# A change to a kernel

A Trainium2 kernel in raw Bass. Each change is traced through the code before it is run; then its result is given, and at the end why.

## The inputs

From the reference program:

~~~python
D_MODEL = 1024
BATCH = 1
SEQ = 512
DEPTH = 1
CHUNK = 64
D_MIX = D_MODEL
HEAD_DIM = 64
D_RWKV = D_MIX // 2
D_SB = D_MIX - D_RWKV
H_RWKV = D_RWKV // HEAD_DIM
H_SB = D_SB // HEAD_DIM
DECAY_LORA = 64
ICLR_LORA = 64
GATE_LORA = 128
VRES_LORA = 32
C_RWKV = 3 * D_RWKV + DECAY_LORA + ICLR_LORA + GATE_LORA
C_IN = C_RWKV + 3 * D_SB
SB_BLOCK = 128
N_EXPERTS = 32
TOP_K = 4
D_FF_EXPERT = D_MODEL
SWIGLU_ALPHA = 1.702
SWIGLU_LIMIT = 7.0
MOE_BLOCK = 128
NORM_EPS = 1e-6
GN_EPS = 1e-5 * HEAD_DIM
L2_EPS = 1e-12
CONV_WIDTH_A = D_MODEL // 2
CONV_K = 3
N_HEADS = 8
N_KV_GROUPS = 2
HEADS_PER_GROUP = N_HEADS // N_KV_GROUPS
ATTN_WIDTH = N_HEADS * HEAD_DIM
KV_WIDTH = N_KV_GROUPS * HEAD_DIM
CMP_BLOCK = 32
CMP_STRIDE = 16
SEL_BLOCK = 64
N_SEL = 16
WINDOW = 512
Q_BLOCK = 128
N_NSA_BRANCH = 3
ROPE_THETA = 10000.0
D_FF = 2816
N_MERGE = 2
EPS = 1e-6
NEG = -1e30
FORCE = 1e9
IN_COLS = sum(SPLIT_SIZES)
_drawn_inputs = setup_inputs
def setup_inputs(seed=0):
    out = dict(first_inputs(seed))
    for name, value in second_inputs(seed + 1).items():
        if name != "x":
            out[name + "_2"] = value
    return out
def setup_inputs(seed=0):
    import zlib
    import numpy as np
    out = dict(_drawn_inputs(seed))
    spreads = {}
    factors = {'norm1_g': 4.444,
     'decay_up': 2.854,
     'iclr_a0': 3.349,
     'k_k': 15.176,
     'lnx_w': 29.619,
     'lnx_b': 28.436,
     'q_norm_g': 6.024,
     'k_norm_g': 8.0,
     'sb_out_g': 18.217,
     'router_b': 15.018,
     'exp_b1': 8.0,
     'exp_b2': 25.41,
     'norm1_g_2': 3.165,
     'q_norm_g_2': 34.812,
     'k_norm_g_2': 34.208,
     'cmp_k_pe_2': 23.743,
     'cmp_v_pe_2': 33.072,
     'norm2_g_2': 15.36,
     'ffn_conv_b_2': 22.551,
     'norm2_g': 4.672}
    for name, (base, spread) in spreads.items():
        noise = np.random.default_rng([zlib.crc32(name.encode()), seed]).standard_normal(out[name].shape)
        drawn = base * np.exp(spread * noise) if base else spread * noise
        out[name] = jnp.asarray(drawn.astype(out[name].dtype))
    for name, factor in factors.items():
        out[name] = (out[name] * factor).astype(out[name].dtype)
    return out
~~~

## The kernel

This version passes the check below. Parts that the changes do not touch are left out, as marked.

~~~python
from contextlib import ExitStack
import numpy as np
import concourse.bass as bass
from concourse import mybir
ALU = mybir.AluOpType
ACT = mybir.ActivationFunctionType
AX = mybir.AxisListType
F32 = mybir.dt.float32
I32 = mybir.dt.int32
U32 = mybir.dt.uint32
BF16 = mybir.dt.bfloat16
P = 128
T = 512
D = 1024
KD = D // P
NT = T // P
# ... lines 17 to 25 left out
N_CMP = 31
# ... lines 27 to 39 left out
SG = 32
GROUPS = 3
CAP = GROUPS * SG
MAX_PASS = -(-T // CAP)
# ... lines 44 to 52 left out
    at, out = 0, {}
# ... lines 54 to 58 left out
CONST_AT, CONST_N = offsets(CONST_COLS)
def constants():
# ... lines 61 to 64 left out
    row, col = i[:, None], i[None, :]
# ... lines 66 to 92 left out
    at = CONST_AT["eps"]
# ... lines 94 to 101 left out
        self.at = {k: i for i, k in enumerate(keys)}
# ... lines 103 to 149 left out
    before = [[("gu", KF - 5, 3)] * 2, [("gu", KF - 3, 3)] * 2, [("fd", 0, 7), ("fd", 0, 3)], [("fd", 1, 7), ("fd", 1, 3)]]
# ... lines 151 to 173 left out
def program(nc, a, out):
# ... lines 175 to 194 left out
        two, high, main = (6, 2, 0) if g < GATE_PAIRS else (4, 0, 6)
# ... lines 196 to 216 left out
    with ExitStack() as ctx:
# ... lines 218 to 222 left out
        xT = sb("xT", [P, KD, T])
        hT = sb("hT", [P, KD, T])
# ... lines 225 to 232 left out
        psum = ctx.enter_context(nc.psum_tensor("psum", [P, 8 * T], F32))
        bank = [psum[:, i * T:(i + 1) * T] for i in range(8)]
# ... lines 235 to 237 left out
        def col(name, j=0):
            return vec[:, VEC_AT[name] + j:VEC_AT[name] + j + 1]
        def A(i, n=1):
            return arena[:, i * T:(i + n) * T]
        def R(i, n=1):
            return ring[:, i * T:(i + n) * T]
        ident = const("ident")
        ones = const("ones")
        head_ones = const("head_ones")
        eps = lambda j: cst[:, CONST_AT["eps"] + j:CONST_AT["eps"] + j + 1]
# ... lines 248 to 253 left out
        sq_ready, ss_done, rs_ready, h_ready = (sem(n) for n in ("sq_ready", "ss_done", "rs_ready", "h_ready"))
# ... lines 255 to 280 left out
        rows_ready, mix_mm, sum_ready, choice_chain, passed = (sem(n) for n in (
            "rows_ready", "mix_mm", "sum_ready", "choice_chain", "passed"))
        yr_in = [sem(f"yr_in{t}") for t in range(NT - 1)]
        yr_last = [sem(f"yr_last{r}") for r in range(TOP_K)]
        square2 = A(0, KD).rearrange("p (k t) -> p k t", k=KD)
        SS_BANK = (4, 0, 0, 4)
        moe_chain, pool_turn = sem("moe_chain"), sem("pool_turn")
        cw_in = sem("cw_in")
        x2_ready, sums_ready = sem("x2_ready"), sem("sums_ready")
        scaled_ready = sem("scaled_ready")
# ... lines 291 to 298 left out
        mg_ready, conv_ready, silu_ready, out_sent = (sem(n) for n in ("mg_ready", "conv_ready", "silu_ready", "out_sent"))
        zs = lambda m, n=1: A(m, n)
        q_sb, k_sb = A(14, 4).rearrange("p (c t) -> p c t", c=4), A(18, 4).rearrange("p (c t) -> p c t", c=4)
# ... lines 302 to 308 stand in the diff
        bonus = R(32, 4).rearrange("p (c t) -> p c t", c=4)
        gT = R(36, 4).rearrange("p (c t) -> p c t", c=4)
        aT = R(40, 4).rearrange("p (c t) -> p c t", c=4)
# ... lines 312 to 317 left out
        hflat = hT[:, :, :].rearrange("p k t -> p (k t)")
# ... lines 319 to 352 left out
        h2_d = nc.dram_tensor("h2_rows", (T, D), F32).ap()
        y_d = nc.dram_tensor("expert_rows", ((EXPERTS - 1) * CAP, D), F32).ap()
# ... lines 355 to 385 left out
        MIXED = GROUPS + NT + KD
# ... lines 387 to 463 left out
        before = {}
# ... lines 465 to 559 left out
        def _(sp):
# ... lines 561 to 564 left out
            for (kind, i), s, after in loads:
                if (kind, i) == ("ada", 2):
                    sp.dma_start(xT[:, :, :], a["xT"]).then_inc(x_in, 16)
# ... lines 568 to 616 left out
            passes = sp.value_load(n_pass[0:1, 0:1], min_val=1, max_val=MAX_PASS)
# ... lines 618 to 629 left out
            for r in range(TOP_K):
                sp.wait_ge(yr_last[r], passes * 16)
            for name, _ in chunks2:
# ... lines 633 to 645 left out
                elif name == "wa":
                    sp.dma_start(slot2(name, 4, D), w_a).then_inc(got, 16)
                elif name == "wb":
                    for g in range(2):
                        sp.dma_start(slot2(name, 4, D)[g * HD:(g + 1) * HD], w_b[g]).then_inc(got, 16)
# ... lines 651 to 653 left out
                elif name[0] == "w_o":
                    sp.dma_start(slot2(name, 4, D), w_o[:, 4 * name[1]:4 * name[1] + 4, :]).then_inc(got, 16)
# ... lines 656 to 666 left out
            for q in range(KD // 2):
                tile_evacuated(sp, ("fd", q, 4))
                tile_evacuated(sp, ("fd", q, 5))
                sp.dma_start(o[:, 2 * q + 1, :], xT[:, 2 * q + 1, :]).then_inc(out_sent, 16)
                tile_evacuated(sp, ("fd", q, 3))
                tile_evacuated(sp, ("fd", q, 2))
                sp.dma_start(o[:, 2 * q, :], xT[:, 2 * q, :]).then_inc(out_sent, 16)
            sp.wait_ge(out_sent, 16 * KD)
        @block.gpsimd
        def _(pool):
# ... lines 677 to 680 left out
            passes = pool.value_load(n_pass[0:1, 0:1], min_val=1, max_val=MAX_PASS)
# ... lines 682 to 692 left out
            def store(j, e):
                pool.wait_ge(ye_sb, j * EXPERTS + (e + 2))
                pool.sem_inc(pool_turn, 1)
                for q in range(QT4):
                    dst = y_rows[bass.ds(e, 1)][:, :, :, q * 256:(q + 1) * 256].rearrange("a s i n -> i (a s) n")
                    pool.dma_start(dst, Y[q * SG:(q + 1) * SG]).then_inc(y_out, 16)
# ... lines 699 to 701 left out
            y_rows = y_d.rearrange("(e s i) n -> e s i n", s=GROUPS, i=SG)
            with pool.Fori(0, passes) as j:
# ... lines 704 to 717 left out
                for i in range(NT * TOP_K):
                    if i == 11:
                        pool.wait_ge(mix_mm, j * MIXED + GROUPS)
# ... lines 721 to 728 left out
            pool.wait_ge(x2_ready, 1)
# ... lines 730 to 736 left out
        def _(act):
            chained = [0]
            def link(ins):
                chained[0] += 1
                ins.then_inc(act_chain, 1)
                act.wait_ge(act_chain, chained[0])
# ... lines 743 to 745 left out
                   .then_inc(evac[plan.bank(key)], 1)
            def square(k):
# ... lines 748 to 755 stand in the diff
                    act.activation(hT[:, k, :], hT[:, k, :], ACT.Identity, scale=gain[:, k:k + 1], bias=mod[:, shift + k:shift + k + 1])\
                       .then_inc(h_ready, 1)
# ... lines 758 to 766 left out
            def scaled(m):
                act.wait_ge(filled, plan.at["z", m] + 1)
                act.activation(zs(m), bank[plan.bank(("z", m))][:, :], ACT.Copy, scale=omu[:, m:m + 1]).then_inc(z_scaled, 1)
            def gates(c):
                take(("wag", c, 0), sigw[:, c, :], ACT.Sigmoid, bias=col("decay_w0", c))
                take(("wag", c, 1), aT[:, c, :], ACT.Sigmoid, bias=col("iclr_a0", c))
# ... lines 773 to 800 left out
            for c in range(4):
                if c == 2:
                    scaled(2)
                for k in range(NT):
                    act.activation(E2[:, c, k, :], E1[:, c, k, :], ACT.Exp, scale=DECAY_K, bias=nmids[:, c, k:k + 1])
                    act.activation(E1[:, c, k, :], E1[:, c, k, :], ACT.Exp, scale=-DECAY_K, bias=mids[:, c, k:k + 1]).then_inc(exp_ready, 1)
            act.activation(start_decay, mids, ACT.Exp)
            act.activation(small[:, 32:48], small[:, 0:16], ACT.Exp, scale=-1.0).then_inc(exp_ready, 1)
# ... lines 809 to 811 left out
            act.activation(kkr, bank[b][0:16, :], ACT.Sqrt).then_inc(evac[b], 1)
# ... lines 813 to 819 left out
            act.activation(qkr, bank[b][0:16, :], ACT.Sqrt, scale=eps(2)[0:16], bias=eps(3)[0:16]).then_inc(evac[b], 1)
# ... lines 821 to 849 left out
            for g in range(NT):
                act.wait_ge(inv_mm, 3 * NT + g + 1)
                act.activation(XTF[g][0:HD, :, HD:P], packed(bank[2 * g][0:HD, :]), ACT.Copy, scale=-1.0).then_inc(inv_sb, 1)
            def softplus(h):
# ... lines 854 to 862 left out
                for kt in range(NT):
                    act.activation(sb_e(h, kt), sb_e(h, kt), ACT.Ln, bias=1.0).then_inc(ln_ready, 1)
# ... lines 865 to 870 left out
            def take_y(t):
                act.wait_ge(filled, plan.at["yT", t] + 1)
                src = bank[plan.bank(("yT", t))]
                for c in range(4):
                    ins = act.activation(mixT(c)[:, t * P:(t + 1) * P], src[:, c * P:(c + 1) * P], ACT.Identity,
                                         scale=col("lnx_w", c), bias=col("lnx_b", c))
# ... lines 877 to 879 left out
            for h in range(NH):
                if h == NH - 2:
                    act.wait_ge(var_ready, NT)
                    act.activation(ystd, yvar, ACT.Sqrt, scale=1.0 / HD, bias=eps(1)).then_inc(std_ready, 1)
                    act.preload_act_table_set("natural_log_exp_and_others")
# ... lines 885 to 894 left out
            act.activation(ostd, ovar, ACT.Sqrt, scale=1.0 / HD, bias=eps(0)).then_inc(std_ready, 1)
            for t in range(NT):
                act.wait_ge(filled, plan.at["oT", t] + 1)
                src = bank[plan.bank(("oT", t))]
                for c in range(4):
                    ins = act.activation(mixT(4 + c)[:, t * P:(t + 1) * P], src[:, c * P:(c + 1) * P], ACT.Copy,
                                         scale=col("sb_out_g", c))
# ... lines 902 to 921 left out
            passes = act.value_load(n_pass[0:1, 0:1], min_val=1, max_val=MAX_PASS)
            def load_b1(e):
                rows = a["exp_b1"][0][bass.ds(e, 1), :].rearrange("o (m q x) -> o q m x", q=QT4, x=64)
                for q in range(QT4):
                    act.dma_start(B1_ROWS[q * SG:q * SG + 1].rearrange("p (m x) -> p m x", x=64), rows[:, q]).then_inc(b1_in, 16)
            def expert(j, e):
                it = j * EXPERTS + e
                act.wait_ge(glu_ready, it + 1)
                act.activation(SGM, G, ACT.Sigmoid, scale=1.702).then_inc(sig_ready, 1)
            with act.Fori(0, passes) as j:
# ... lines 932 to 940 left out
                for s in range(GROUPS):
                    act.wait_ge(mix_mm, j * MIXED + (s + 1))
                    act.activation(LAST_AT[s], bank[5 + s][:, :], ACT.Copy).then_inc(last_sb, 1)
# ... lines 944 to 951 stand in the diff
                    f, lo = {1: (0, 0), 6: (0, HALF), 7: (1, HALF), 4: (1, 0)}[n]
                    key = ("qk", g, n)
                    take(key, qk_tile(g, f)[:, lo:lo + HALF], ACT.Copy, bank[plan.bank(key)][:, 0:HALF])
            act.wait_ge(qn_sq, 1)
            act.activation(nmax[:, 0:48], nmax[:, 0:48], ACT.Sqrt, scale=1.0 / HD, bias=eps(0)).then_inc(qn_rt, 1)
# ... lines 957 to 965 left out
            def gate_step(g, n):
                key = ("mh", g, n)
                half = bank[plan.bank(key)][:, 0:HALF]
                low, high = slice(0, HALF), slice(HALF, T)
# ... lines 970 to 991 left out
            for i, (g, n) in enumerate(GATE_PRODUCTS):
                if i == 7:
                    act.wait_ge(kc_sq, 1)
                    act.activation(cstat[0:N_CMP, 0:2], cstat[0:N_CMP, 0:2], ACT.Sqrt, scale=1.0 / HD, bias=eps(0)[0:N_CMP]).then_inc(kc_rt, 1)
# ... lines 996 to 1086 left out
        def _(dve):
            chained = [0]
            def link(ins):
                chained[0] += 1
                ins.then_inc(dve_chain, 1)
                dve.wait_ge(dve_chain, chained[0])
# ... lines 1093 to 1167 left out
            def sum_gate_w(g):
# ... lines 1169 to 1172 left out
                yield
                dve.tensor_tensor(w_sum(g, 2), gate_w(g, 0, 0), gate_w(g, 0, 1), ALU.subtract).then_inc(sums_ready, 1)
                yield
                dve.wait_ge(sums_ready, QK_SUMS + 4 + 4 * g + 1)
                dve.tensor_tensor(w_sum(g, 1), w_sum(g, 0), gate_w(g, 0, 0), ALU.subtract).then_inc(sums_ready, 1)
                yield
                dve.wait_ge(sums_ready, QK_SUMS + 4 + 4 * g + 3)
                dve.tensor_tensor(w_sum(g, 3), gate_w(g, 1, 0), w_sum(g, 1), ALU.subtract).then_inc(sums_ready, 1)
                yield
# ... lines 1182 to 1197 left out
            def add_out(g, n):
# ... lines 1199 to 1204 left out
                x = xT[:, 2 * g + f, t * HALF:(t + 1) * HALF]
# ... lines 1206 to 1213 left out
            def add_step(g, n):
# ... lines 1215 to 1218 left out
                elif n == 3:
                    add_gate(g, 3)
# ... lines 1221 to 1235 stand in the diff
            dve.wait_ge(tables_act, 1)
            dve.tensor_tensor(cond, sigc, vec[:, VEC_AT["c"]:VEC_AT["c"] + KD], ALU.mult).then_inc(tables_dve, 1)
# ... lines 1238 to 1270 left out
            ada(0)
            ada(1)
# ... lines 1273 to 1284 stand in the diff
                dve.scalar_tensor_tensor(out=zs(m)[:, 1:T], in0=bank[b][:, 0:T - 1], scalar=col("shift_mu", m),
                                         in1=zs(m)[:, 1:T], op0=ALU.mult, op1=ALU.add).then_inc(evac[b], 1)
            def key_scale(c):
                tile_evacuated(dve, ("z", 4 + c))
                dve.tensor_scalar(kkT[:, c, :], zs(4 + c), col("k_k", c), None, ALU.mult).then_inc(kk0_ready, 1)
            def key_rate(c):
                tile_evacuated(dve, ("wag", c, 1))
                t = bonus[:, c, :]
                link(dve.tensor_scalar(t, aT[:, c, :], col("k_a", c), omka[:, c:c + 1], ALU.mult, ALU.add))
# ... lines 1294 to 1318 left out
            for c in range(4):
                tile_evacuated(dve, ("wag", c, 0))
                for k in range(NT):
                    ins = dve.tensor_tensor_scan(E1[:, c, k, :], ones, sigw[:, c, k * P:(k + 1) * P], 0.0, ALU.mult, ALU.add)
# ... lines 1323 to 1332 left out
            for c in range(4):
                tile_evacuated(dve, ("z", c))
                dve.scalar_tensor_tensor(out=bonus[:, c, :], in0=zs(c), scalar=col("r_k", c), in1=zs(4 + c),
# ... lines 1336 to 1338 left out
            dve.reciprocal(kkr, kkr).then_inc(inverse_ready, 1)
# ... lines 1340 to 1349 left out
            dve.reciprocal(qkr, qkr).then_inc(inverse_ready, 1)
# ... lines 1351 to 1478 left out
            for h in range(NH):
                for piece, step in pieces_of(h):
# ... lines 1481 to 1487 left out
                    elif h == NH - 2 and piece == "low":
                        dve.wait_ge(std_ready, 1)
                        link(dve.reciprocal(ystd, ystd))
                        for k in range(NT):
                            y = by_head(y_at(k))
                            rs = ystd[:, k * NH:(k + 1) * NH].rearrange("p (c j) -> p c j", j=2)
                            dve.tensor_tensor(y, y, rs[:, :, :, None].to_broadcast([P, 4, 2, HD]), ALU.mult).then_inc(yn_ready, 1)
# ... lines 1495 to 1502 left out
            link(dve.reciprocal(ostd, ostd))
            for t in range(NT):
                o = o_tok[:, t, :].rearrange("p (h d) -> p h d", h=NH)
                dve.tensor_tensor(o, o, ostd[:, t * NH:(t + 1) * NH, None].to_broadcast([P, NH, HD]), ALU.mult).then_inc(on_ready, 1)
            for m in range(KD):
                b = plan.bank(("wo", m))
                dve.wait_ge(filled, plan.at["wo", m] + 1)
                dve.scalar_tensor_tensor(out=xT[:, m, :], in0=bank[b][:, :], scalar=mod[:, 16 + m:17 + m], in1=xT[:, m, :],
# ... lines 1511 to 1519 stand in the diff
            link_evac(dve.tensor_tensor(LG, bank[plan.bank(("lgT",))][:, 0:P].rearrange("p (t e) -> p t e", t=NT),
                                        row("router_b")[:, None, :].to_broadcast([P, NT, EXPERTS]), ALU.add), ("lgT",))
# ... lines 1522 to 1524 left out
            dve.tensor_tensor(TOPG, TOPV[:, :, 0:TOP_K], TOPV[:, :, 0:1].to_broadcast([P, NT, TOP_K]), ALU.subtract).then_inc(top_ready, 1)
# ... lines 1526 to 1529 left out
            every = const("expert")[:, None, :].to_broadcast([P, NT, EXPERTS])
            for r in range(TOP_K):
                ins = dve.tensor_tensor(PICK[r], every, TOPF[:, :, r:r + 1].to_broadcast([P, NT, EXPERTS]), ALU.is_equal)
# ... lines 1533 to 1539 left out
            link(dve.reciprocal(GSUM, GSUM))
            link(dve.tensor_tensor(TOPG, TOPG, GSUM[:, :, None].to_broadcast([P, NT, TOP_K]), ALU.mult))
            for r in range(TOP_K):
                ins = dve.tensor_tensor(PICK[r], PICK[r], TOPG[:, :, r:r + 1].to_broadcast([P, NT, EXPERTS]), ALU.mult)
# ... lines 1544 to 1567 left out
            passes = dve.value_load(n_pass[0:1, 0:1], min_val=1, max_val=MAX_PASS)
# ... lines 1569 to 1572 left out
            def spread_bias():
                dve.stream_shuffle(B1_ALL, B1_ROWS, [0] * SG).then_inc(moe_chain, 1)
            def mark_slots(j, n):
                dve.wait_ge(idx_mm, j * LOOKS + n + 1)
                for t in range(NT):
                    dve.tensor_scalar(OH[:, t, :].rearrange("p (q s) -> p q s", q=QT4), const("iota", SG)[:, None, :].to_broadcast([P, QT4, SG]), SLOT_IN[:, t, bass.ds(n, 1)], None, ALU.is_equal)
                    ins = dve.scalar_tensor_tensor(out=OH_ID[:, t, :, :], in0=const("iota", GROUPS)[:, :, None].to_broadcast([P, GROUPS, 2]),
                                                   scalar=SLOT_GROUP[:, t, bass.ds(n, 1)], op0=ALU.is_equal, op1=ALU.mult,
                                                   in1=token[:, t, None, :].to_broadcast([P, GROUPS, 2]))
                ins.then_inc(oh_ready, 1)
            def split_slots(j):
                dve.tensor_scalar(SLOT_GROUP, POS, float(SG), None, ALU.is_ge).then_inc(choice_chain, 1)
                dve.wait_ge(choice_chain, j * CHOICE_LINKS + 1)
                dve.scalar_tensor_tensor(out=SLOT_GROUP, in0=POS, scalar=2.0 * SG, in1=SLOT_GROUP, op0=ALU.is_ge, op1=ALU.add).then_inc(choice_chain, 1)
                dve.wait_ge(choice_chain, j * CHOICE_LINKS + 2)
                dve.scalar_tensor_tensor(out=SLOT_IN, in0=SLOT_GROUP, scalar=-float(SG), in1=POS, op0=ALU.mult, op1=ALU.add).then_inc(choice_chain, 1)
# ... lines 1589 to 1617 left out
            def turn_activations(j, e):
# ... lines 1619 to 1621 left out
                dve.transpose(aT2.rearrange("p (m c i) -> p m c i", c=2, i=SG), GT).then_inc(aT_sb, 1)
# ... lines 1623 to 1628 left out
            with dve.Fori(0, passes) as j:
# ... lines 1630 to 1671 left out
                for t in range(NT):
                    ins = dve.scalar_tensor_tensor(out=LAST_GATE[:, t, :], in0=const("iota", GROUPS), scalar=SLOT_GROUP[:, t, EXPERTS - 1:EXPERTS],
                                                   in1=GATE[:, t, EXPERTS - 1:EXPERTS].to_broadcast([P, GROUPS]), op0=ALU.is_equal, op1=ALU.mult)
                ins.then_inc(choice_chain, 1)
                dve.wait_ge(choice_chain, j * CHOICE_LINKS + 10)
                for s in range(GROUPS):
                    for t in range(NT):
                        ins = dve.tensor_scalar(LAST_SRC[s][:, t, :].rearrange("p (q i) -> p q i", q=QT4),
                                                const("iota", SG)[:, None, :].to_broadcast([P, QT4, SG]),
# ... lines 1681 to 1697 left out
                for m in range(KD):
                    dve.wait_ge(mix_mm, j * MIXED + (GROUPS + NT + m))
                    dve.scalar_tensor_tensor(out=xT[:, m, :], in0=bank[m][:, :], scalar=mod[:, 40 + m:41 + m], in1=xT[:, m, :],
# ... lines 1701 to 1703 left out
                dve.wait_ge(passed, j + 1)
            dve.sem_inc(x2_ready, 1)
            def sum_qk_w(c):
# ... lines 1707 to 1717 stand in the diff
                dve.wait_ge(sums_ready, 4 + 4 * u + 1)
                dve.tensor_tensor(w_sum(u, 1), w_sum(u, 0), qk_h(u, 0, 0), ALU.subtract).then_inc(sums_ready, 1)
                dve.wait_ge(sums_ready, 4 + 4 * u + 3)
# ... lines 1721 to 1726 left out
                x = qk_tile(g, f)[:, lo:lo + HALF]
                dve.tensor_tensor(x, x, bank[plan.bank(key)][:, 0:HALF], ALU.add).then_inc(evac[plan.bank(key)], 1)
# ... lines 1729 to 1740 stand in the diff
                if i == 14:
                    for t in range(NT):
# ... lines 1743 to 1753 left out
            link(dve.reciprocal(nmax[:, 0:48], nmax[:, 0:48]))
            link(dve.tensor_scalar(stats[:, :, 0:8], stats[:, :, 0:8], HD ** -0.5, None, ALU.mult))
            def rotate(n, x1, x2, o1, o2, t):
# ... lines 1757 to 1759 left out
                if len(shape) == 4:
                    cs = [c[:, None, None, :].to_broadcast(shape) for c in (cos, sin)]
                else:
                    cs = [c[:, None, :].to_broadcast(shape) for c in (cos, sin)]
# ... lines 1764 to 1775 left out
            def add_positions(j, name, key):
                b = plan.bank(key)
                dve.wait_ge(filled, plan.at[key] + 1)
                for half in range(2):
                    at = VEC_AT[name] + half * CMP_STRIDE
                    ins = dve.tensor_tensor(kv_pe[j][half].rearrange("p (n i) -> p n i", i=CMP_STRIDE),
                                            bank[b][:, :].rearrange("p (n i) -> p n i", i=CMP_STRIDE),
                                            vec[:, None, at:at + CMP_STRIDE].to_broadcast([P, T // CMP_STRIDE, CMP_STRIDE]), ALU.add)
                ins.then_inc(evac[b], 1)
            for t in range(NT):
# ... lines 1786 to 1789 left out
                link(dve.tensor_tensor(q, q, stats[:, t, 0:8, None].to_broadcast([P, 8, HD]), ALU.mult))
                link(dve.tensor_tensor(q, q, row("q_norm_g_2")[:, None, :].to_broadcast([P, 8, HD]), ALU.mult))
# ... lines 1792 to 1795 left out
                link(dve.tensor_tensor(k, k, stats[:, t, 8:12].rearrange("p (b g) -> p b g", b=2)[:, :, :, None].to_broadcast([P, 2, 2, HD]), ALU.mult))
                g = row("k_norm_g_2")[:, HD:3 * HD].rearrange("p (b d) -> p b d", b=2)[:, :, None, :].to_broadcast([P, 2, 2, HD])
# ... lines 1798 to 1801 left out
                if t in (1, 2):
                    for _ in sum_gate_w(t - 1):
                        pass
# ... lines 1805 to 1823 left out
            def masked_scores(t):
                sc = hk(crow[t % 2])
                bias = const("cmp_bias")[:, t * 32:t * 32 + N_CMP]
# ... lines 1827 to 1834 left out
                dve.tensor_tensor(sc, sc, cmx[:, :, None].to_broadcast([P, NH, N_CMP]), ALU.subtract).then_inc(cs_ready, 1)
            def gated_weights(t):
# ... lines 1837 to 1843 left out
                dve.tensor_tensor(sc, sc, ok[:, None, :].to_broadcast([P, NH, N_CMP]), ALU.mult).then_inc(cp_ready, 1)
# ... lines 1845 to 1887 left out
            def spread_work():
                product(3)
                yield
                yield from convolve(0)
                for c in range(4):
# ... lines 1893 to 1895 left out
                    yield
                    if c < 3:
                        yield from convolve(c + 1)
                first, second = sum_gate_w(GATE_PAIRS), sum_gate_w(GATE_PAIRS + 1)
                for what in (first, first, 0, first, 1, first, 2, second, 3, 4, second, 5, second, 6, second):
                    if what in range(KD):
                        branch(what)
                    else:
                        next(what)
                    yield
            spread = spread_work()
# ... lines 1907 to 1919 left out
            for p in range(1, PAIRS):
# ... lines 1921 to 1924 left out
                for _ in range(spread_steps(p)):
                    next(spread)
# ... lines 1927 to 1949 left out
            for g, n in GATE_PRODUCTS:
                add_out(g, n)
                if n == 3:
                    if g + 2 < KD // 2:
                        sum_out_w(g + 2)
# ... lines 1955 to 1960 stand in the diff
            gate_low(1)
            up_high(0)
            for m in range(KF):
# ... lines 1964 to 1968 left out
                conv(A(24 + m % 2), A(22 + m % 2), [col("ffn_conv_w_2", KF * j + m) for j in range(3)], col("ffn_conv_b_2", m), conv_ready)
# ... lines 1970 to 2006 left out
            def add_down(q, n):
# ... lines 2008 to 2013 left out
                x = xT[:, 2 * q + f, t * HALF:(t + 1) * HALF]
# ... lines 2015 to 2041 left out
        def _(pe):
            mm = pe.matmul
            def turn(key, parts, rows=P):
                b = plan.bank(key)
                pe.wait_ge(evac[b], plan.turn(key))
                for c, x in enumerate(parts):
                    ins = pe.transpose(bank[b][0:rows, c * P:(c + 1) * P], x, ident)
                ins.then_inc(filled, 1)
            def fill(key, parts, cols=T, tiles_from=None):
# ... lines 2051 to 2053 left out
                dst = bank[b][:, 0:cols]
                for i, (l, r) in enumerate(parts):
                    if tiles_from is not None:
# ... lines 2057 to 2067 stand in the diff
                    ins = mm(bank[5][:, 4 * n + j:4 * n + j + 1], acc[n % 2][:, j * P:(j + 1) * P], ones[:, 0:1], start=True, stop=True)
                ins.then_inc(mod_mm, 1)
            pe.wait_ge(x_in, 32)
            sum_mod(0)
            sum_mod(1)
            for k in range(KD):
# ... lines 2074 to 2079 stand in the diff
            def win(name, width=512):
                at = slot_of["win", name] * MAX_CHUNK
                return ring[:, at:at + KD * width].rearrange("p (k n) -> p k n", k=KD)
            def z_tile(name, j):
# ... lines 2084 to 2086 left out
                fill(("z", WIN[name][1][j]), [(w[:, k, j * P:(j + 1) * P], hT[:, k, :]) for k in range(KD)],
                     tiles_from=0 if (name, j) == ("lora", 0) else None)
            def v_tile(t):
# ... lines 2090 to 2092 left out
                fill(("v", t), [(hT[:, k, t * P:(t + 1) * P], win("sv")[:, k, :]) for k in range(KD)])
            def gates(c):
                cs = slice(c * P, (c + 1) * P)
# ... lines 2096 to 2116 left out
            def turn_tokens(k, j):
                ks = slice(k * P, (k + 1) * P)
# ... lines 2119 to 2297 left out
            def logits(h, new, again):
# ... lines 2299 to 2308 left out
                for kt in (0, 1, 3, 2):
                    if new:
                        ins = mm(sb_logits(kt), k_sb[hp, c, kt * P:(kt + 1) * P], q_sb[hp, c, kt * P:T], start=(kt != 3), stop=True,
                                 skip_group_check=True)
                        if kt == 2:
                            ins.then_inc(l_mm, 1)
                    if again:
                        mm(sb_sums(kt), k_sb[gp, d, kt * P:(kt + 1) * P], q_sb[gp, d, kt * P:T], start=(kt != 3), stop=True,
                           skip_group_check=True)
            def sums(h, kts):
                pe.wait_ge(sp_ready, h * NT + NT)
                for kt in kts:
                    dst = sb_sums(kt)
                    ins = mm(dst, const("neg_tri"), sb_e(h, kt), start=False, stop=True, skip_group_check=True)
                    for k2 in range(kt + 1, NT):
                        ins = mm(dst[:, (k2 - kt) * P:], const("neg_ones"), sb_e(h, k2), start=False, stop=True, skip_group_check=True)
                    ins.then_inc(r_mm, 1)
            def values(h):
                hs = slice(h * HD, (h + 1) * HD)
# ... lines 2328 to 2331 left out
                for t in range(NT):
                    for kt in range(t + 1):
                        ins = mm(sb_out[:, t * HD:(t + 1) * HD], sb_w(kt)[:, (t - kt) * P:(t - kt + 1) * P], v_sb[:, kt, hs],
                                 start=(kt == 0), stop=(kt == t), skip_group_check=True)
# ... lines 2336 to 2383 left out
            for m in range(KD):
                mixed_out(m, upper)
                if m >= 2:
# ... lines 2387 to 2392 stand in the diff
            for k in range(KD):
                pe.wait_ge(h_ready, KD + k + 1)
                for t in range(NT):
                    ins = mm(bank[b][t * EXPERTS:(t + 1) * EXPERTS, 0:P], router_w[:, k, :], hT[:, k, t * P:(t + 1) * P],
# ... lines 2397 to 2400 left out
            for t in range(NT):
                ts = slice(t * P, (t + 1) * P)
                for i in range(2):
                    turn(("ht", t, i), [hT[:, 4 * i + c, ts] for c in range(4)])
            pe.wait_ge(route_ready, 1)
            for t in range(NT):
                fill(("pos", t), [(ones, SEL[:, i, :]) for i in range(t)] + [(const("strict"), SEL[:, t, :])], cols=EXPERTS)
            fill(("cnt",), [(ones, SEL[:, t, :]) for t in range(NT)], cols=EXPERTS)
# ... lines 2409 to 2411 left out
            for t in range(NT):
                for q in range(QT4):
                    ins = mm(bank[b][q * EXPERTS:(q + 1) * EXPERTS, t * P:(t + 1) * P], GATE[:, t, :], ident, start=True, stop=True)
# ... lines 2415 to 2421 left out
            passes = pe.value_load(n_pass[0:1, 0:1], min_val=1, max_val=MAX_PASS)
# ... lines 2423 to 2428 left out
            def hidden(j, e, freed, first=0):
# ... lines 2430 to 2432 left out
                for k in range(KD):
                    pe.wait_ge(w1_in[k], it * 16 + 16)
                    w = w1_slot(k).rearrange("p (m q x) -> p q m x", q=QT4, x=64)
                    for s in range(GROUPS):
                        for q in range(QT4):
                            ins = mm(bank[first + s][q * SG:(q + 1) * SG, :], XG[:, k, s * SG:(s + 1) * SG], w[:, q],
# ... lines 2439 to 2441 left out
            def rows(j, e):
# ... lines 2443 to 2445 left out
                for k in range(KD):
                    if k % 2 == 0:
                        pe.wait_ge(w2_in[k // 2], it * 16 + 16)
                    for s in range(GROUPS):
                        for q in range(QT4):
                            ins = mm(bank[3 + s // 2][q * SG:(q + 1) * SG, (s % 2) * 256:(s % 2 + 1) * 256], aT2k[:, s, k // 2, k % 2, :],
                                     w2_slot(k)[:, q * 256:(q + 1) * 256], start=(k == 0 and s != 1), stop=(k == KD - 1),
                                     skip_group_check=True)
                            if s == GROUPS - 1:
                                ins.then_inc(w2_free, 1)
            with pe.Fori(0, passes) as j:
# ... lines 2457 to 2473 left out
                for s in range(GROUPS):
                    for t in range(NT):
                        ins = pe.transpose(bank[5 + s][:, t * P:(t + 1) * P], LAST_SRC[s][:, t, :], ident)
                    ins.then_inc(mix_mm, 1)
                pe.wait_ge(ye_sb, j * EXPERTS + (EXPERTS + 1))
                pe.wait_ge(last_sb, j * GROUPS + GROUPS)
                for half in range(2):
                    for q in range(QT4):
                        qp = slice(q * SG, (q + 1) * SG)
                        mm(bank[2 * q + half][:, :], B2[qp, half * P:(half + 1) * P], GATE_T[qp, :], start=True, stop=True, skip_group_check=True)
                for s in range(GROUPS):
                    for half in range(2):
                        for q in range(QT4):
                            qp = slice(q * SG, (q + 1) * SG)
                            ins = mm(bank[2 * q + half][:, :], Y[qp, s, half * P:(half + 1) * P], LAST_AT[s][qp, :], start=False, stop=True,
                                     skip_group_check=True)
                ins.then_inc(y_free, 1)
                for t in range(NT):
                    pe.wait_ge(sum_ready, j * NT + (t + 1))
                    total = YR[t * TOP_K]
                    for m in range(KD):
                        ins = mm(bank[m][:, t * P:(t + 1) * P], total[:, m * P:(m + 1) * P], ident, start=False, stop=True,
                                 skip_group_check=True)
                        if m == KD - 1 or t == NT - 1:
# ... lines 2498 to 2506 stand in the diff
                pe.wait_ge(evac[b], plan.turn(key))
                left, right, h_sums, w_sums = {
                    1: (qk_h(g, 0, 0), qk_w(g, 0, 0), 0, 0), 2: (qk_h(g, 1, 0), qk_w(g, 1, 0), 0, 0),
# ... lines 2510 to 2519 left out
                for k in range(4):
                    if (g, n) == (0, 1):
                        pe.wait_ge(h_ready, 2 * KD + k + 1)
                    ins = mm(bank[b][:, 0:HALF], left[:, k, :], right[:, k, :], start=(k == 0 and n in (1, 2, 5)), stop=(k == 3),
                             skip_group_check=True)
# ... lines 2525 to 2529 left out
            fill(("kc",), [(w[:, k, 0:P], hT[:, k, :]) for k in range(KD)])
            fill(("vc",), [(w[:, k, P:2 * P], hT[:, k, :]) for k in range(KD)])
            for t in range(NT):
                fill(("g2", t), [(hT[:, k, t * P:(t + 1) * P], w[:, k, 256:280]) for k in range(KD)], cols=24)
            def project(key):
# ... lines 2535 to 2538 left out
                fill(key, [(w[:, k, c * P:(c + 1) * P], hT[:, k, :]) for k in range(KD)])
            def gate_product(g, n):
# ... lines 2541 to 2551 left out
                for k in range(4):
                    ins = mm(bank[b][:, 0:HALF], left[:, k, :], right[:, k, :], start=(k == 0 and n in (1, 2, 5)), stop=(k == 3),
                             skip_group_check=True)
# ... lines 2555 to 2560 left out
            for i in range(CMP_BLOCK):
                for g in range(2):
                    gp = slice(g * HD, (g + 1) * HD)
# ... lines 2564 to 2584 left out
            pe.transpose(bank[b][:, 0:N_CMP], kcn, ident[0:N_CMP, 0:N_CMP]).then_inc(filled, 1)
# ... lines 2586 to 2704 left out
            for p in range(PAIRS):
# ... lines 2706 to 2708 left out
                for _ in range(loop_steps(p)):
                    next(beside)
                weigh(p)
            for what, m, n in last_gates():
# ... lines 2713 to 2719 left out
                wb = slot2("wb", 4, D)
                fill(("mg", m, 3), [(wb[:, k, m * P:(m + 1) * P], ybT[:, k, :]) for k in range(4)])
            def out_product(g, n):
# ... lines 2723 to 2739 left out
                for k in range(4):
                    ins = mm(bank[b][:, 0:HALF], left[:, k, :], right[:, k, :], start=(k == 0 and n in (1, 2, 5)), stop=(k == 3),
                             skip_group_check=True)
                ins.then_inc(filled, 1)
            for i, (g, n) in enumerate(GATE_PRODUCTS):
                if i in (15, 20, 26):
                    for k in range(2):
                        sum_square(3, 2 * (15, 20, 26).index(i) + k)
# ... lines 2748 to 2753 stand in the diff
                pe.wait_ge(evac[b], plan.turn(key))
                left, right, summed = {
                    1: (w_part(m, 0, 0), h_part(0, 0), 0), 2: (w_part(m, 1, 0), h_part(1, 0), 0),
# ... lines 2757 to 2768 left out
                for k in range(4):
                    ins = mm(bank[b][:, 0:HALF], left[:, k, :], right[:, k, :], start=(k == 0 and n in (1, 2, 5)), stop=(k == 3),
                             skip_group_check=True)
# ... lines 2772 to 2774 left out
            def down_product(q, n):
# ... lines 2776 to 2791 left out
                for k in range(HK):
# ... lines 2793 to 2796 left out
                    ins = mm(bank[b][:, 0:HALF], left, right, start=(k == 0 and n in (1, 2, 5)), stop=(k == HK - 1), skip_group_check=True)
# ... lines 2798 to 2800 left out
def kernel(**inputs):
# ... lines 2802 to 2818 left out
    arrays = dict(vecs=vecs, consts=constants(),
                  xT=np.ascontiguousarray(i["x"][0].T.reshape(KD, P, T).transpose(1, 0, 2)))
# ... lines 2821 to 2832 left out
~~~

## The check

Each version is built for the chip and then run in the instruction-level simulator with its race detector on. The run must end, and the outputs must be finite and agree with the reference within bounds. A version can fail by a data race, a semaphore race, a deadlock, NaN or inf, wrong values, a read of memory that it has not written, or a refusal by the build. The simulator fills memory that was never written with NaN and refuses most reads of bytes that still belong to an earlier tile.

## Change 1, to the kernel above

~~~diff
--- before.py
+++ after.py
@@ -302,7 +302,10 @@
         v_sb = A(22, 4).rearrange("p (t n) -> p t n", t=4)
         up_wa, up_g = A(26), A(27)
         acc = [A(28), A(29)]
-        rstd = A(30)
+        root_q = A(30)[:, 0:P]
+        SPREAD_BANK = 4
+        SS_AT = (1, 3, None, 6)
+        SPREAD_AT = (2, 4, 5, 7)
         KR = R(16, 8).rearrange("p (c j t) -> p c j t", c=4, j=2)
         ktT = R(24, 4).rearrange("p (c t) -> p c t", c=4)
         btT = R(28, 4).rearrange("p (c t) -> p c t", c=4)
@@ -748,8 +751,8 @@
                 act.activation(hT[:, k, :], xT[:, k, :], ACT.Square).then_inc(sq_ready, 1)
             def root(stage):
                 if stage != 2:
-                    act.wait_ge(ss_done, (1, 2, None, 3)[stage])
-                act.activation(rstd, bank[SS_BANK[stage]][:, :], ACT.Sqrt, scale=1.0 / D, bias=eps(0)).then_inc(rs_ready, 1)
+                    act.wait_ge(ss_done, SS_AT[stage])
+                act.activation(root_q, bank[SS_BANK[stage]][:, 0:P], ACT.Sqrt, scale=1.0 / D, bias=eps(0)).then_inc(rs_ready, 1)
             def scale_shift(stage, shift):
                 for k in range(KD):
                     act.wait_ge(scaled_ready, stage * (KD + 1) + k + 2)
@@ -944,8 +947,8 @@
                 for k in range(KD):
                     act.wait_ge(x2_tile, j * KD + (k + 1))
                     act.activation(square2[:, k, :], xT[:, k, :], ACT.Square).then_inc(sq2_ready, 1)
-                act.wait_ge(mix_mm, j * MIXED + MIXED)
-            act.wait_ge(x2_ready, 1)
+            act.preload_act_table_set("sqrt_and_others")
+            act.wait_ge(mix_mm, passes * MIXED)
             root(2)
             for g, n in GATE_PRODUCTS:
                 if n in (1, 4, 6, 7):
@@ -1221,15 +1224,18 @@
                     if g % GATE_PAIRS + 2 < GATE_PAIRS:
                         for _ in sum_gate_w(g + 2):
                             pass
+            def invert_root(stage):
+                dve.wait_ge(rs_ready, 2 * stage + 1)
+                dve.reciprocal(root_q, root_q).then_inc(rs_ready, 1)
             def norm_plain(stage, name):
-                dve.wait_ge(rs_ready, stage + 1)
-                link(dve.reciprocal(rstd, rstd))
+                dve.wait_ge(ss_done, SPREAD_AT[stage])
                 for k in range(KD):
-                    dve.scalar_tensor_tensor(out=hT[:, k, :], in0=xT[:, k, :], scalar=col(name, k), in1=rstd,
+                    dve.scalar_tensor_tensor(out=hT[:, k, :], in0=xT[:, k, :], scalar=col(name, k), in1=bank[SPREAD_BANK][:, :],
                                              op0=ALU.mult, op1=ALU.mult).then_inc(h_ready, 1)
-            def scale_tiles():
+            def scale_tiles(stage):
+                dve.wait_ge(ss_done, SPREAD_AT[stage])
                 for k in range(KD):
-                    dve.tensor_tensor(hT[:, k, :], xT[:, k, :], rstd, ALU.mult).then_inc(scaled_ready, 1)
+                    dve.tensor_tensor(hT[:, k, :], xT[:, k, :], bank[SPREAD_BANK][:, :], ALU.mult).then_inc(scaled_ready, 1)
             dve.wait_ge(tables_in, 32)
             dve.tensor_scalar(omka, vec[:, VEC_AT["k_a"]:VEC_AT["k_a"] + 4], -1.0, 1.0, ALU.mult, ALU.add)
             dve.tensor_scalar(omu, vec[:, VEC_AT["shift_mu"]:VEC_AT["shift_mu"] + NZ], -1.0, 1.0, ALU.mult, ALU.add)
@@ -1273,12 +1279,11 @@
             angles()
             ada(2)
             ada(3)
-            dve.wait_ge(rs_ready, 1)
-            link(dve.reciprocal(rstd, rstd))
+            invert_root(0)
             modulation(0, 16, 4)
             dve.scalar_tensor_tensor(out=gain[:, :], in0=mod[:, 8:16], scalar=1.0, in1=vec[:, VEC_AT["norm1_g"]:VEC_AT["norm1_g"] + KD],
                                      op0=ALU.add, op1=ALU.mult).then_inc(scaled_ready, 1)
-            scale_tiles()
+            scale_tiles(0)
             def shift(m):
                 b = plan.bank(("z", m))
                 dve.wait_ge(z_scaled, SHIFTED.index(m) + 1)
@@ -1511,9 +1516,8 @@
                                          op0=ALU.mult, op1=ALU.add).then_inc(evac[b], 1)
             dve.scalar_tensor_tensor(out=gain[:, :], in0=mod[:, 32:40], scalar=1.0, in1=vec[:, VEC_AT["norm2_g"]:VEC_AT["norm2_g"] + KD],
                                      op0=ALU.add, op1=ALU.mult).then_inc(scaled_ready, 1)
-            dve.wait_ge(rs_ready, 2)
-            link(dve.reciprocal(rstd, rstd))
-            scale_tiles()
+            invert_root(1)
+            scale_tiles(1)
             dve.wait_ge(filled, plan.at["lg",] + 1)
             dve.tensor_copy(logits_T, bank[plan.bank(("lg",))][:, 0:P]).then_inc(evac[plan.bank(("lg",))], 1)
             dve.wait_ge(filled, plan.at["lgT",] + 1)
@@ -1707,11 +1711,14 @@
                 g = 2 * c
                 loaded2(dve, ("q2", "kv2")[c])
                 dve.tensor_tensor(qk_sum(g, 0), qk_w(g, 0, 1), qk_w(g, 0, 0), ALU.subtract).then_inc(sums_ready, 1)
+                yield
                 dve.tensor_tensor(qk_sum(g, 2), qk_w(g, 1, 1), qk_w(g, 0, 1), ALU.subtract).then_inc(sums_ready, 1)
+                yield
                 dve.wait_ge(sums_ready, 12 * c + 1)
                 dve.tensor_tensor(qk_sum(g, 1), qk_w(g, 1, 1), qk_sum(g, 0), ALU.subtract).then_inc(sums_ready, 1)
                 dve.wait_ge(sums_ready, 12 * c + 3)
                 dve.tensor_tensor(qk_sum(g, 3), qk_w(g, 1, 0), qk_sum(g, 1), ALU.subtract).then_inc(sums_ready, 1)
+                yield
             def sum_qk_h(u):
                 dve.tensor_tensor(w_sum(u, 0), qk_h(u, 0, 1), qk_h(u, 1, 1), ALU.add).then_inc(sums_ready, 1)
                 dve.tensor_tensor(w_sum(u, 2), qk_h(u, 0, 0), qk_h(u, 0, 1), ALU.subtract).then_inc(sums_ready, 1)
@@ -1729,12 +1736,18 @@
             def tile_formed(c, t):
                 for n in ((2, 3), (4, 5))[t % 2]:
                     tile_evacuated(dve, ("qk", 2 * c + t // 2, n))
-            sum_qk_w(0)
+            q_sums = sum_qk_w(0)
+            next(q_sums)
+            invert_root(2)
+            next(q_sums)
             norm_plain(2, "norm1_g_2")
+            for _ in q_sums:
+                pass
             dve.wait_ge(h_ready, 3 * KD)
             sum_qk_h(0)
             sum_qk_h(1)
-            sum_qk_w(1)
+            for _ in sum_qk_w(1):
+                pass
             for i, (g, n) in enumerate(GATE_PRODUCTS):
                 if n in (2, 3, 7):
                     add_qk(g, 5 if n == 7 else n)
@@ -1955,6 +1968,7 @@
                     else:
                         dve.wait_ge(filled, plan.at["w_o", g, 3] + 1)
                         sum_w(g - 2)
+            invert_root(3)
             norm_plain(3, "norm2_g_2")
             sum_h()
             gate_low(0)
@@ -2057,11 +2071,22 @@
                         pe.wait_ge(h_ready, tiles_from + i + 1)
                     ins = mm(dst, l, r, start=(i == 0), stop=(i == len(parts) - 1))
                 ins.then_inc(filled, 1)
+            def sum_quarters(stage, k, squares):
+                for q in range(NT):
+                    ins = mm(bank[SS_BANK[stage]][q * SG:(q + 1) * SG, 0:P], ones[:, 0:SG], squares[:, k, q * P:(q + 1) * P],
+                             start=(k == 0), stop=(k == KD - 1), skip_group_check=True)
+                return ins
             def sum_square(stage, k):
                 pe.wait_ge(sq_ready, (0, 1, None, 2)[stage] * KD + k + 1)
-                ins = mm(bank[SS_BANK[stage]][:, :], ones, hT[:, k, :], start=(k == 0), stop=(k == KD - 1))
+                ins = sum_quarters(stage, k, hT)
                 if k == KD - 1:
                     ins.then_inc(ss_done, 1)
+            def spread(stage):
+                pe.wait_ge(rs_ready, 2 * stage + 2)
+                for q in range(NT):
+                    ins = mm(bank[SPREAD_BANK][:, q * P:(q + 1) * P], ident[:, q * SG:q * SG + 1].to_broadcast([P, P]), root_q,
+                             start=True, stop=True)
+                ins.then_inc(ss_done, 1)
             def sum_mod(n):
                 pe.wait_ge(ada_used, n + 1)
                 for j in range(4):
@@ -2074,6 +2099,7 @@
                 sum_square(0, k)
             sum_mod(2)
             sum_mod(3)
+            spread(0)
             def loaded(name):
                 s = slot_of["win", name]
                 pe.wait_ge(slot_in[s], 16 * load_of["win", name])
@@ -2387,6 +2413,7 @@
                     sum_square(1, m - 2)
             for k in range(KD - 2, KD):
                 sum_square(1, k)
+            spread(1)
             pe.wait_ge(moe_in, 16)
             b = plan.bank(("lg",))
             pe.wait_ge(evac[b], plan.turn(("lg",)))
@@ -2498,9 +2525,10 @@
                             ins.then_inc(mix_mm, 1)
                 for k in range(KD):
                     pe.wait_ge(sq2_ready, j * KD + (k + 1))
-                    ins = mm(bank[SS_BANK[2]][:, :], ones, square2[:, k, :], start=(k == 0), stop=(k == KD - 1))
+                    ins = sum_quarters(2, k, square2)
                 ins.then_inc(mix_mm, 1)
             pe.wait_ge(x2_ready, 1)
+            spread(2)
             def qk_product(g, n):
                 key = ("qk", g, n)
                 b = plan.bank(key)
@@ -2748,6 +2776,7 @@
                 out_product(g, n)
             for k in range(KD - 2, KD):
                 sum_square(3, k)
+            spread(3)
             def half_product(m, n):
                 key = ("gu", m, n)
                 b = plan.bank(key)
~~~

### Trace

1. The hunks in order.
   - `rstd` becomes `root_q = A(30)[:, 0:P]`; `SPREAD_BANK = 4`, `SS_AT` and `SPREAD_AT` are new.
   - ACT `root` waits `SS_AT[stage]` and reads columns 0:128 of the sum bank.
   - ACT loses the per-pass `mix_mm` wait and the `x2_ready` wait; it gains a Sqrt table preload and `mix_mm >= passes * MIXED`.
   - DVE gets `invert_root` (`rs_ready`), and the normalizations read bank 4 after `ss_done`.
   - Stages 0 and 1 call these, and `sum_qk_w` becomes a generator run around stage 2.
   - `invert_root(3)` is added.
   - PE gets `sum_quarters` and `spread`, with calls in stages 0 to 3.

2. Values of the new sums. For q=0..3 the output is `bank[...][q * SG:(q + 1) * SG, 0:P]`, that is partitions 0-31, 32-63, 64-95 and 96-127, columns 0-127. The stationary operand is `ones[:, 0:SG]` and the moving one is tokens 128q..128q+127. Row 32q+i thus holds the sum for token 128q+t in column t. `start=(k == 0)` comes once per quadrant. The Trainium skill's PSUM page says the clear covers the bank times the quadrants written, so the start for q=1 leaves quadrant 0's bits alone. Trips k=1..7 add. All 128 rows are written, so ACT reads nothing stale.

3. Values of the spread. The stationary operand is `ident[:, q * SG:q * SG + 1].to_broadcast([P, P])`, so lhsT[p, m] is 1 only at p=32q. Output[m, t] = root_q[32q, t], stored at column 128q+t. All 512 tokens arrive in order. Each `start=True` clears the bank's bits but no data, and nothing accumulates; `sum_mod` packs bank 5 in the same manner. Both operands are fp32 in SBUF and one output has 128 columns, so legality holds as far as is visible; a zero step along the free dimension is an ordinary element step.

4. DVE operands: `in0=xT`, `in1=bank[SPREAD_BANK]`. That is one tensor input from PSUM, within the skill's limit of one, and the output goes to SBUF.

5. Counts of `rs_ready`: root 0 gives 1, `invert_root(0)` waits 1 and gives 2, and spread waits 2. Stage 1: 3, wait 3, 4, wait 4. Stage 2: 5, wait 5, 6, wait 6. Stage 3: 7, wait 7, 8, wait 8. Counts of `ss_done`: sum 1, spread 2, sum 3, spread 4, spread 5 (stage 2 sums count in `mix_mm`), sum 6, spread 7. `SS_AT` (1, 3, None, 6) and `SPREAD_AT` (2, 4, 5, 7) agree.

6. Can stage 0 lock? PE: squares, `sum_mod(2)`, `sum_mod(3)`, `spread(0)`. DVE: `ada(2)`, `ada(3)`, `invert_root(0)`, `modulation`, `scale_tiles(0)`. The sum_mods need only the ada steps in front of the inversion, and modulation needs the sum_mods in front of the spread. No cycle.

7. Reuse of `root_q`. Root 1 on ACT overwrites it after `ss_done >= 3`, signalled by a matmul later than `spread(0)` on PE; matmuls complete in program order per the skill's TensorE page. Root 2 follows the final `mix_mm`, later than `spread(1)`; root 3 follows `ss_done` 6, later than `spread(2)`. In-place squares in hT are overwritten only after spread, hence after every sum.

8. `mix_mm` arithmetic. MIXED = 3+4+8 = 15. Per pass: 3 transposes, t=0..2 one each (3), t=3 eight, and the squares one; 15 in all. `passes * MIXED` is therefore the last square sum of the last pass, and `passes` is already loaded on ACT.

9. Does dropping the in-loop wait let ACT overwrite `square2` early? At pass 1, ACT waits `x2_tile >= 9`. DVE produces that after `mix_mm >= 15 + 7 = 22`, which PE reaches only past pass 0's squares at 15. `LAST_AT` writes wait 16 or more, and SGM waits `glu_ready`, which presumably follows the new pass's matmuls through unprinted DVE lines. The visible writes are covered. Whatever ACT does at lines 932 to 940 is not visible.

10. Does dropping `x2_ready` on ACT matter? Root 2 reads bank 0 after its final sum and writes A(30). The final sum lies behind all eight `x2_tile` steps, so DVE's reads of the banks are over. Later `take` calls need PE tiles issued behind `pe.wait_ge(x2_ready, 1)`. PE's next write to bank 0 cannot precede the ACT read, since `spread(2)` stands between and waits on `rs_ready` 6. Aliases of A(30) in the expert phase are not printed.

11. `spread` overwrites bank 4: who still reads it? Stage 0 and 3: ACT's root, closed by `rs_ready`. Stage 1: DVE's reads of wo tiles precede `invert_root(1)` on the same queue, and the squares of every xT tile had to be summed first. Stage 2: DVE's read of `bank[4]` for m=4 precedes the last squares.

12. After spread, DVE reads bank 4 for eight tiles while PE may start its next fill. Stage 0's first z tile waits `h_ready` tile by tile, `lg` waits `KD + k + 1`, and `("qk", 0, 1)` waits `2 * KD + k + 1`. Such a tile may begin after one read. If its planned bank were 4, PE would collide with seven remaining reads. Later fills at stages 0 and 1 stand behind all eight `h_ready` counts, hence behind all DVE reads. The bank plan is left out; no printed line puts any of these first tiles in bank 4, so this stays open without becoming a fault.

13. Generator order: sum 0, invert, sum 2, normalize, then wait 1, sum 1, wait 3, sum 3. `sums_ready` still reaches 4 before `sum_qk_h(0)`, whose first wait is 5. `("qk", 0, 1)` needs no sums. The second call is drained fully, reaching wait 13 and 15 as before. Nothing circular appears.

14. Stage 3: squares go in at i=15, 20 and 26 (two each), then the last two, then spread. The sum occupies bank 4 as it already did. DVE finishes `add_out` before `invert_root(3)`, so PE's output tiles are released. The preload of the Sqrt set only names a table; Sqrt needs it.

15. Weighing: counts, layout and lifetimes close. The riskiest access is DVE reading bank 4 beside the first following fill; `h_ready` closes it for later z and router fills, and for the first ones only the unseen bank plan decides. The forecast is a pass, with a PSUM race on bank 4 as the main alternative.

Verdict before the run: it passes the check (chance of passing: 73 in 100).

### Result

The version passed the check. It also gave the right result on a Trainium2 chip.

## Why change 1 passed

A near version failed with a data race:

~~~text
PsumBankConflict: PSUM bank conflict (core 0): PE WRITE(psum) and the earlier PE WRITE(psum) both use PSUM bank 4, partitions 0-31, and nothing orders them: the earlier instruction is PE instruction #49 and engine PE is only synchronized with PE instructions through #40. PSUM collision: two Tensor Engine matmuls from different row tiles (stationary operands at SBUF partitions 0 and 32, tiling mode 32x128) write the same PSUM bank quadrant (partitions 0-127 and 0-127) without ordering. The PE array runs different row tiles of one tiling mode concurrently; on trn2 this is NRT error 1004 (PSUM_COLLISION) at 4 or more fp32 columns per matmul and silently wrong sums at 1-2 columns.
[cut]
~~~

From that version to this one:

~~~diff
--- before.py
+++ after.py
@@ -2085,7 +2085,6 @@
                 pe.wait_ge(rs_ready, 2 * stage + 2)
                 for q in range(NT):
-                    qp = slice(q * SG, (q + 1) * SG)
-                    ins = mm(bank[SPREAD_BANK][:, q * P:(q + 1) * P], ident[qp, q * SG:q * SG + 1].to_broadcast([SG, P]), root_q[qp, :],
-                             start=True, stop=True, skip_group_check=True)
+                    ins = mm(bank[SPREAD_BANK][:, q * P:(q + 1) * P], ident[:, q * SG:q * SG + 1].to_broadcast([P, P]), root_q,
+                             start=True, stop=True)
                 ins.then_inc(ss_done, 1)
             def sum_mod(n):
~~~

The easiest place to break is `spread`, where four matmuls in a row write bank 4 with no wait between them. `ident[:, q * SG:q * SG + 1].to_broadcast([P, P])` with `root_q` takes all 128 partitions as contraction rows. Every matmul then uses the same full-height row tile, and the one-hot column picks row 32q, because every other row meets a zero.

The near version sliced both operands to `qp`, 32 rows starting at 0, 32, 64 and 96. Those are different row tiles writing all 128 partitions of one bank. The message names stationary operands at partitions 0 and 32, so q=0 and q=1, likely in `spread(0)`. Writing different columns does not help.

The rule stands in the message and in the Trainium skill's PSUM page: row tiles of one tiling mode may run at once and must not share a bank quadrant without ordering. These outputs are 128 columns wide, where the message gives error 1004; the near version on a chip: not run.

`sum_quarters` also splits its work in four, but by output partitions: its contraction is full height and its quadrants are disjoint, which that page allows.

The trace in hindsight. The forecast was right. Steps 2, 3 and 5 carry the values and counts: 2, 4, 6, 8 on `rs_ready` and 1 to 7 on `ss_done` recount correctly, as do MIXED = 15 and the waits 9 and 22 of step 9.

Step 3 quoted the deciding stationary operand but tested only its values, the bits and the operand form. Whether four unwaited matmuls into bank 4 share a row tile was never asked, so the real risk closed by luck of the right line.

Steps 9, 10 and 12 leaned on lines left out. The simulator pass with its race detector settles for the simulator the doubts about the A(30) aliases and the bank of the first fill after each spread. It settles the `square2` reuse across passes only if the run took more than one pass: `passes` is loaded at run time and its value is not printed.

To carry over. When several matmuls write one PSUM bank with no wait between them, compare the start partitions and heights of their stationary operands: slices at different 32-row starts are different row tiles, and in one tiling mode they collide in a shared bank quadrant even at disjoint columns. Full-height operands with one-hot selection keep one row tile.
